# A change to a kernel

A Trainium2 kernel in raw Bass. Each change is traced through the code before it is run; then its result is given, and at the end why.

## The inputs

From the reference program:

~~~python
D_MODEL = 1024
BATCH = 1
SEQ = 256
DEPTH = 1
HEAD_DIM = 64
RWKV_HEADS = 8
RWKV_WIDTH = RWKV_HEADS * HEAD_DIM
MOBA_HEADS = 8
MOBA_WIDTH = MOBA_HEADS * HEAD_DIM
DECAY_LORA = 64
AAA_LORA = 64
GATE_LORA = 160
MOBA_BLOCK = 256
MOBA_TOPK = 3
Q_CHUNK = 64
ROT_DIM = HEAD_DIM // 4
ROPE_THETA = 500000.0
D_FF = 2816
CONV_WIDTH = 3
NORM_EPS = 1e-6
GN_EPS = 64e-5
N_BRANCH = 2
RWKV_IN = 3 * RWKV_WIDTH + DECAY_LORA + AAA_LORA + GATE_LORA
MOBA_IN = 3 * MOBA_WIDTH
GATE_IN = N_BRANCH * D_MODEL
IN_COLS = RWKV_IN + MOBA_IN + GATE_IN
DEPTH_2 = 2
CHUNK = 64
Q_BLOCK = 128
N_MIXERS = 2
N_HEADS = 16
D_ATT = N_HEADS * HEAD_DIM
SSM_GROUP = 16
D_SSM = D_MODEL
N_GROUPS = D_SSM // SSM_GROUP
STATE = 64
_FF_RAW = -(-8 * D_MODEL // 3)
D_FF_2 = -(-_FF_RAW // 256) * 256
N_FOX = (DEPTH_2 + 1) // 2
N_S5 = DEPTH_2 // 2
EPS = 1e-6
DT_MIN = 1e-3
DT_MAX = 1e-1
_drawn_inputs = setup_inputs
def setup_inputs(seed=0):
    out = dict(first_inputs(seed))
    for name, value in second_inputs(seed + 1).items():
        if name != "x":
            out[name + "_2"] = value
    return out
def setup_inputs(seed=0):
    import zlib
    import numpy as np
    out = dict(_drawn_inputs(seed))
    spreads = {}
    factors = {'w_decay_up': 5.408,
     'rwkv_ln_g': 5.681,
     'rwkv_ln_b': 4.033,
     'q_norm_g': 8.0,
     'k_norm_g': 8.0,
     'ffn_conv_b': 3.472,
     'fox_q_gain_2': 4.602,
     'fox_k_gain_2': 4.59,
     's5_lam_re_2': 8.0,
     's5_c_re_2': 2.684,
     's5_c_im_2': 2.681,
     'mix_post_gain_2': 2.981,
     'ffn_pre_gain_2': 2.71,
     'ffn_post_gain_2': 3.9}
    for name, (base, spread) in spreads.items():
        noise = np.random.default_rng([zlib.crc32(name.encode()), seed]).standard_normal(out[name].shape)
        drawn = base * np.exp(spread * noise) if base else spread * noise
        out[name] = jnp.asarray(drawn.astype(out[name].dtype))
    for name, factor in factors.items():
        out[name] = (out[name] * factor).astype(out[name].dtype)
    return out
~~~

## The kernel

This version passes the check below. Parts that the changes do not touch are left out, as marked.

~~~python
from contextlib import ExitStack
import numpy as np
import concourse.bass as bass
from concourse import mybir
ALU = mybir.AluOpType
ACT = mybir.ActivationFunctionType
F32 = mybir.dt.float32
F32R = mybir.dt.float32r
BF16 = mybir.dt.bfloat16
I32 = mybir.dt.int32
AX = mybir.AxisListType.X
P = 128
S = 256
# ... lines 14 to 55 left out
NVEC = _n
# ... lines 57 to 62 left out
NCON = _n
# ... lines 64 to 113 left out
def order_of_work():
# ... lines 115 to 145 left out
    def stream(name, nk, acts, after=None, banks=None):
# ... lines 147 to 150 left out
        def use(n, kp, j, sub, done):
# ... lines 152 to 154 left out
            emit("product", name, n, k, j, banks[j].name, acts.name, acts.k0, first, last, done,
                 both_sides(acts.tok[k])[j], banks[j].free if first else ())
# ... lines 157 to 220 left out
    def to_acts(src, ready, acts, nk, gain=None, k0=0, extra=(), kbs=None):
        for kb in kbs or range(nk // 2):
            b, p, k = bank(), new(), k0 + 2 * kb
            emit("to_acts", p, src, kb, acts.name, acts.k0 + k, gain and (gain[0], gain[1] + k), b.name, b.free,
                 [kb_of(ready[j], kb) for j in range(2)], extra)
            acts.tok[k] = acts.tok[k + 1] = ("lo_of", p, 1)
            if gain is not None:
                acts.tok[k] = ("lo_of", p, 0)
# ... lines 229 to 247 left out
    def flat(ready):
        return tuple(e for part in ready for e in part) if isinstance(ready, list) else (ready,)
# ... lines 250 to 260 left out
    def take(dst, name, j, c0, w, func, b, extra=()):
        assert norm["tok"] is not None
        emit("take", dst, name, j, c0, w, func, b.name, norm["tok"], extra)
# ... lines 264 to 292 left out
    def heads_T(src, dst, nt_, ready, gain=None, extra=(), kbs=None):
# ... lines 294 to 299 left out
        return tuple(toks)
# ... lines 301 to 352 left out
    def take_z(name, dst, w, mu0):
        tiles = [(i, min(P, w - i * P)) for i in range((w + P - 1) // P)]
        done = ()
        for kb in range(0, len(tiles), 2):
# ... lines 357 to 360 left out
            zb_free[ib] = tuple(("z", name, kb, sub) for sub in range(n))
# ... lines 362 to 461 left out
    attention("m", 8, qk_t, tuple(("take", "mv", j) for j in range(2)), fill)
# ... lines 463 to 545 left out
    def residual(stage, names, nk, acts, first, between=None):
# ... lines 547 to 549 left out
        banks = whole(stream(names[0], nk, acts))
# ... lines 551 to 554 left out
        whole(stream(names[1], nk, acts, {(0, TAIL - 1): lambda b_: add(1, 0, b_), (1, 1): lambda b_: first(),
# ... lines 556 to 562 left out
    def conv_tiles(i, n, a_dst, a_name, ca, b_dst, b_name, cb):
        held = {}
        def across(u):
            held[u] = (bank(), bank())
            for part, b, dst, name, c0 in ((0, held[u][0], a_dst, a_name, ca), (1, held[u][1], b_dst, b_name, cb)):
                b.held = True
                emit("conv_T", i, u, part, dst, name, c0, b.name, b.free)
# ... lines 570 to 608 left out
    x2_all = tuple(e for j in range(2) for c in range(2) for e in x2[j][c])
# ... lines 610 to 613 left out
    def postnorm(names, nk, acts, then=None, begun=None, beside_tail=lambda banks: None):
# ... lines 615 to 633 left out
        banks = whole(begun or stream(names[0], nk, acts))
# ... lines 635 to 638 left out
        banks = whole(stream(names[1], nk, acts, {(0, 0): beside_tail, (0, 1): biases, (0, TAIL - 1): half_way, (1, 2): lambda b_: first()}))
        take_in(1, 1, banks)
        close(1)
        gain_free[0] = tuple(("post_times", i, c, j) for c in range(2) for j in range(2))
        norm["h"] = tuple(("post", i, c, j) for c in range(2) for j in range(2))
# ... lines 644 to 671 left out
    def forget_gates():
# ... lines 673 to 678 left out
        emit("forget_mm", b.name, b.free, tuple(e for k in range(8) for e in both_sides(main.tok[k])))
# ... lines 680 to 765 left out
    fox_ready = tuple(qk_t) + (("forget_q",), ("forget_part", 2), ("chead",))
    attention("f", 16, fox_ready, tuple(("take", f"fv{c}", j) for c in range(2) for j in range(2)), step4, q_o)
# ... lines 768 to 772 left out
    x3_all = tuple(e for j in range(2) for c in range(2) for e in x3[j][c])
# ... lines 774 to 848 left out
    def drive(m_):
        bs = [bank() for _ in range(4)]
        emit("drive", m_, [b.name for b in bs], [b.free for b in bs], tuple(u_t[m_]))
# ... lines 852 to 859 left out
    def near(m_, banks):
# ... lines 861 to 881 left out
    turn(1)
    emit("s5_add", 1)
    next(g)
    turn(2)
    turn(3)
    banks = whole(g)
    for j in range(2):
        take("h", "si1", j, 512, 512, "Copy", banks[j])
    emit("s5_scan", 0)
    near(0, si_banks)
    u_t[1].extend(heads_T("h", "uT", 8, us_ready, kbs=[2, 3]))
    emit("s5_add", 2)
    emit("s5_scan", 1)
    drive(1)
    emit("s5_add", 3)
    emit("s5_states", 0)
    emit("s5_scan", 2)
    emit("s5_states", 1)
    emit("s5_scan", 3)
    emit("s5_states", 2)
    emit("s5_states", 3)
    turn(4)
    emit("s5_add", 4)
    emit("s5_far", 0, [b.name for b in y_banks[0]])
    near(1, banks)
    turn(5)
    emit("s5_add", 5)
    turn(6)
    turn(7)
    split_next()
    parts(0)
    parts(1)
    emit("s5_scan", 4)
    emit("s5_add", 6)
    emit("s5_scan", 5)
    emit("s5_add", 7)
    emit("s5_states", 4)
    split_next()
    emit("s5_scan", 6)
    emit("s5_states", 5)
    sg = [stream("sg0", 8, main, banks=si_banks)]
    next(sg[0])
    next(sg[0])
    emit("s5_scan", 7)
    emit("s5_states", 6)
    b2 = [bank() for _ in range(2)]
    for b in b2:
        b.held = True
    sg.append(stream("sg1", 8, main, banks=b2))
    next(sg[1])
    emit("s5_states", 7)
    next(sg[1])
    emit("s5_far", 1, [b.name for b in y_banks[1]])
    parts(2)
    parts(3)
    def sigmoids(c, banks):
        for j in range(2):
            emit("glu_gate", c, j, banks[j].name)
            banks[j].free = (("glu_gate", c, j),)
            banks[j].held = False
    def gated(kb):
        b = bank()
        emit("glu", kb, b.name, b.free)
        b.free = (("glu_y", kb),)
        main.tok[2 * kb] = main.tok[2 * kb + 1] = ("glu_lo", kb)
    sigmoids(0, whole(sg[0]))
    next(sg[1])
    gated(0)
    gated(1)
    sigmoids(1, whole(sg[1]))
    soon.append(lambda: (gated(2), gated(3)))
    x5, second = postnorm(["so0", "so1"], 8, main, ("ffn_pre", 8))
    x6, _ = swiglu(1, second)
    for c in range(2):
        for j in range(2):
            emit("store", c, j, x6[j][c])
    return order
class Tiles:
    pass
def place(nc, ctx):
# ... lines 962 to 980 stand in the diff
            t.bank[kind, i] = ctx.enter_context(nc.psum_tensor(f"{kind}ps{i}", [P, 512], F32))
    t.acts = {"a": (a_hi, a_lo)}
    with ExitStack() as s1:
        arena = sb("arena", [P, 101 * 256], F32, s1)
        def view(kb, n):
            at0 = int(round(kb * 256))
            return arena[:, at0:at0 + n]
        def halves(kb, n=1024):
            return view(kb, n).rearrange("p (j c) -> p j c", j=2)
        def quarters(kb, n=1024):
            return view(kb, n).rearrange("p (t s) -> p t s", t=4)
        t.yb, t.gates = halves(0), halves(4, 4096)
        t.mq, t.mk, t.mqT, t.mkT, t.mv = halves(4), halves(8), quarters(12), quarters(16), halves(20)
        t.mprob = [view(24, 384), view(25.5, 384)] + [sb(f"mprob{i}", [P, 384], F32, s1)[:, :] for i in (2, 3)]
        t.mprobT = [view(42, 384), sb("mprobT1", [P, 384], F32, s1)[:, :]]
        t.sq = view(30, 512)
        t.rt = view(32, 512).rearrange("p (a n) -> p a n", a=4)
        t.qkg = sb("qkg", [P, 4, 64], F32, s1)
        t.posi = sb("posi", [P, 2], I32, s1)
        t.rope = sb("rope", [P, 6, 2, 8], F32, s1)
        t.mrs = sb("mrs", [P, 32], F32, s1)
        t.mss = t.st[:, 8:40].rearrange("p (i j h) -> p i j h", i=2, j=2)
        t.mrr = t.mrs[:, :].rearrange("p (i j h) -> p i j h", i=2, j=2)
        t.zr, t.zk, t.zv = (quarters(52 + 4 * i) for i in range(3))
        t.lor = view(64, 768).rearrange("p (t s) -> p t s", t=3)
        t.zt = halves(67)
        t.zb = [view(kb, 514).rearrange("p (k s) -> p k s", k=2) for kb in (71, 73.25)]
        t.AR = t.h[:, :, :].rearrange("p j c -> p (j c)").rearrange("p (t c a s) -> p t c a s", t=4, c=2, a=2)
        t.btl, t.ktl = (view(kb, 1024).rearrange("p (t c s) -> p t c s", t=4, c=2) for kb in (28, 32))
        t.Vt = view(36, 1024).rearrange("p (c n) -> p c n", c=2)
        t.Bt, t.Kt = view(40, 512), view(42, 512)
        t.bon, t.gg = quarters(44), quarters(48)
        t.cs = view(76, 1032).rearrange("p (n s) -> p n s", n=8)
        t.Wp = view(80.25, 1032).rearrange("p (n s) -> p n s", n=8)
        t.Wn = view(84.5, 1024).rearrange("p (n s) -> p n s", n=8)
        t.av, t.kk, t.tm = quarters(88.5), quarters(92.5), quarters(96.5)
        t.wlora = view(36, 1024)
        t.wda, t.wgu = t.wlora[:, 0:512], t.wlora[:, 512:1024]
        t.wg2 = view(40, 512)[0:32, :]
        t.r8 = sb("r8", [8, S], F32, s1)
        t.fac = sb("fac", [P, 2, 4], F32, s1)
        t.mmx, t.mnb = sb("mmx", [P, 4, 2], F32, s1), sb("mnb", [P, 4, 2], F32, s1)
        t.msum = sb("msum", [P, 2, 8], F32, s1)
        t.wp1 = t.Wp[:, :, 1:P + 1].rearrange("p (t c) s -> p t c s", t=4)
        t.wp0 = t.Wp[:, :, 0:P].rearrange("p (t c) s -> p t c s", t=4)
        t.wn = t.Wn[:, :, :].rearrange("p (t c) s -> p t c s", t=4)
        t.Sm = view(52, 4096).rearrange("p (h a s) -> p h a s", h=8, a=4)
        t.TT = view(72, 1024).rearrange("p (h s) -> p h s", h=8)
        t.M1 = view(76, 512).rearrange("p (h s) -> p h s", h=8)
        t.Ao = [[view(kb, 512).rearrange("p (h s) -> p h s", h=4) for kb in pair] for pair in ((80, 82), (68, 70))]
        t.RU, t.U = view(84, 512), view(86, 512)
        t.S0 = view(88, 256).rearrange("p (t v) -> p t v", t=4)
# ... lines 1033 to 1039 stand in the diff
        t.aT = [sb(f"aT{i}", [P, 2, S], F32, s3) for i in range(2)]
        t.cv = [sb(f"cv{i}", [P, 2, S], F32, s3) for i in range(2)]
    t.gain = sb("gain0", [P, D])
    t.sqj = sb("sqj", [P, 512])
    with ExitStack() as s4:
        t.fq, t.fk, t.fv, t.fgt = (sb(name, [P, 2, D], F32, s4) for name in ("fq", "fk", "fv", "fgt"))
        t.wf = sb("wf", [P, 8, 16], F32, s4)
        t.wfh, t.wfl = sb("wfh", [P, 8, 8, 16], F32R, s4), sb("wfl", [P, 8, 8, 16], F32R, s4)
        t.fprob = [sb(f"fprob{i}", [P, 384], F32, s4)[:, :] for i in range(4)]
        t.fprobT = [sb(f"fprobT{i}", [P, 384], F32, s4)[:, :] for i in range(2)]
        t.fc = sb("fc", [16, 4, S], F32, s4)
        t.cqt = sb("cqt", [P, 2, 16], F32, s4)
        t.frs = sb("frs", [P, 2, 16], F32, s4)
        t.fmx, t.fnb = sb("fmx", [P, 4, 2], F32, s4), sb("fnb", [P, 4, 2], F32, s4)
        t.fgq = sb("fgq", [P, 1], F32, s4)
        t.cparts = sb("cparts", [P, S], BF16, s4)
        t.chead = sb("chead", [P, 16], BF16, s4)
        t.cone = sb("cone", [P, 16], F32, s4)
        t.fss, t.frr = sb("fss", [P, 64], F32, s4), sb("frr", [P, 64], F32, s4)
        t.fs4 = t.fss[:, :].rearrange("p (i j h) -> p i j h", i=2, j=2)
        t.fr4 = t.frr[:, :].rearrange("p (i j h) -> p i j h", i=2, j=2)
        t.fqT, t.fkT = sb("fqT", [P, 8, S], F32, s4), sb("fkT", [P, 8, S], F32, s4)
    with ExitStack() as s6:
        rot = sb("rot", [P, 4096], F32, s6)
        t.ct, t.stb = (rot[:, 2048 * i:2048 * i + 2048].rearrange("p (i j) -> p i j", i=32) for i in range(2))
        t.tmp512 = [rot[:, 512 * i:512 * i + 512] for i in range(4)]
        t.tmp1024 = [rot[:, 1024 * i:1024 * i + 1024].rearrange("p (k g) -> p k g", k=8) for i in range(4)]
        t.pr = sb("pr", [P, 16, 32], F32, s6)
        t.bt = [sb(f"bt{i}", [P, 8, 2, P], F32, s6) for i in range(4)]
        rdc = sb("rdc", [P, 1024], F32, s6)
        t.rd = [rdc[:, 512 * i:512 * i + 512] for i in range(2)]
        old = CON_AT["bones"]
        t.cc = [sb("cc0", [P, 32, 2, 16], F32, s6)] + [a.rearrange("p (i r c) -> p i r c", i=32, r=2) for a in (t.con[:, old:old + 1024], rdc[:, :])]
        t.bT = [a.rearrange("p (k r c) -> p k r c", k=2, r=2) for a in (t.con[:, old + 1024:old + 1536], t.sqj[:, :])]
        t.eye4 = t.con[:, old + 1536:old + 1568]
        t.skip = t.con[:, old + 1568:old + 1824].rearrange("p (k c) -> p k c", k=8)
# ... lines 1076 to 1084 stand in the diff
    t.sg = [t.h[:, :, 512 * i:512 * (i + 1)] for i in range(2)]
    t.src = {"x": t.x, "h": t.h, "yb": t.yb, "fq": t.fq, "fk": t.fk, "sg0": t.sg[0], "sg1": t.sg[1], "mq": t.mq, "mk": t.mk}
    t.dst = {"mq": t.mq, "mk": t.mk, "mv": t.mv, "zt": t.zt, "gates": t.gates, "at0": t.at[0], "at1": t.at[1], "sg0": t.sg[0], "sg1": t.sg[1],
             "fq": t.fq, "fk": t.fk, "fv": t.fv, "fgt": t.fgt, "h": t.h}
    t.turned = {"mqT": t.mqT, "mkT": t.mkT, "fqT": t.fqT, "fkT": t.fkT, "uT": t.uT}
    t.z = {"lor": t.lor, "zk": t.zk, "zr": t.zr, "zv": t.zv}
    return t
def vcol(t, name, i=0, rows=P):
    return t.vec[0:rows, VEC_AT[name] + i:VEC_AT[name] + i + 1]
def vcols(t, name, n):
    return t.vec[:, VEC_AT[name]:VEC_AT[name] + n]
def const(t, name, n):
    return t.con[:, CON_AT[name]:CON_AT[name] + n]
def heads(ap, n):
    return ap.rearrange("p (h d) -> p h d", h=n)
def wide(ap, n):
    return ap.unsqueeze(2).to_broadcast([ap.shape[0], ap.shape[1], n])
def by2(ap):
    return ap.rearrange("p (k s) -> p k s", k=2)
def by4(ap):
    return ap.rearrange("p (h s) -> p h s", h=4)
def over4(ap):
    return ap.unsqueeze(1).to_broadcast([P, 4, P])
def s5_unit(t, n):
    m_, q = n // 4, n % 4
    flat = t.bt[q][:, :, :, :].rearrange("p k r g -> p (k r g)")[:, 1024 * m_:1024 * m_ + 1024]
    a, b = (flat[:, 512 * i:512 * i + 512].rearrange("p (k r j) -> p k r j", k=4, r=2) for i in range(2))
    tt = slice(16 * m_ + q, 16 * m_ + q + 13, 4)
    cosines, sines = (x[:, tt, :].unsqueeze(2).to_broadcast([P, 4, 2, 64]) for x in (t.ct, t.stb))
    return a, b, flat, cosines, sines, tt
def sync_program(eng, nc, t, s, m, A, out, order):
    sp = Waiter(eng)
    do = {}
    def part(f):
        do[f.__name__] = f
        return f
    def wait_all(events):
        for e in events:
            sp.wait_ge(*m.at(*e))
    def fetch(dst, src, sem, *event):
        nc.sync.dma_start(dst, src).then_inc(m.done(sem, *event, by=16), 16)
    @part
    def ident_load():
        fetch(t.con[:, 0:P], A["ident"], s.ident, "ident")
    @part
    def vec_load():
        fetch(t.vec[:, :], A["vec"], s.con, "con")
    @part
    def x_load(c):
        cols = slice(c * 512, (c + 1) * 512)
        for j in range(2):
            fetch(t.x[:, j, cols], A["x"][j * P:(j + 1) * P, cols], s.x[c, j], "x_in", c, j)
    @part
    def tables():
        fetch(t.con[:, P:NCON], A["con"], s.tab, "con_rest")
        fetch(t.maskw[:, :], A["mask"], s.tab, "tab")
    @part
    def load(n):
        name, kp, w = SLABS[n]
        if n >= NR:
            sp.wait_ge(*m.at("slab", n - NR))
        fetch(t.raw[n % NR][:, 0:2 * w], A["w_" + name][kp], s.raw[n % NR], "raw", n)
    @part
    def moba_loads():
        fetch(t.qkg[:, :, :], A["qkg"], s.att, "gains")
        fetch(t.posi[:, :], A["posi"], s.att, "moba_in")
    @part
    def lora_loads():
        fetch(t.wlora, A["wlora"], s.lora, "wlora")
        fetch(t.wg2, A["wg2"], s.lora, "lora")
    @part
    def load_gain(i, free):
        wait_all(free)
        fetch(t.gain[:, :], A["post"][i:i + 1, :].to_broadcast([P, D]), s.gain, "post_gain", i)
    @part
    def fox_start(x2):
        wait_all(x2)
        fetch(t.wf[:, :, :], A["wf"], s.wf, "wf")
    @part
    def s5_loads(x3):
# ... lines 1165 to 1176 left out
def scalar_program(eng, nc, t, s, m, A, order):
# ... lines 1178 to 1198 left out
    def to_acts(p, src, kb, acts, k, gain, b, freed, ready, extra):
        hi = t.acts[acts][0]
# ... lines 1201 to 1205 left out
        act.wait_ge(*m.at("con"))
# ... lines 1207 to 1210 left out
    def turn_side(p, j, kb, gname, g0, b, freed, ready):
        hi = t.acts["a"][0]
# ... lines 1213 to 1218 left out
    def square_sum(r, j, waits):
        wait_all(waits)
        activate(t.h[:, j, :], t.x[:, j, :], ACT.Square, accum_out=t.st[:, j:j + 1]).then_inc(m.done(s.act_out, "square_sum", r, j), 1)
    @part
    def take(dst, name, j, c0, w, func, b, r, extra):
# ... lines 1224 to 1227 left out
        activate(t.dst[dst][:, j, c0:c0 + w], t.bank[b][:, 0:w], f, scale=t.st[:, 2 + j:3 + j]).then_inc(m.done(s.act_out, "take", name, j), 1)
# ... lines 1229 to 1361 left out
    def y_scale(kb, b, freed):
        act.wait_ge(*m.at("y", kb))
        act.wait_ge(*m.at("grp", "g3", 1))
        activate(t.acts["a"][0][:, 4 + 2 * kb:6 + 2 * kb, :], t.Y[:, 2 * kb:2 * kb + 2, :], ACT.Copy).then_inc(m.done(s.act_out, "y_hi", kb), 1)
# ... lines 1366 to 1375 left out
    def conv_hi(i, u):
        k = 4 * i + 2 * u
        act.wait_ge(*m.at("conv_gate", i, u))
        activate(t.acts["f0"][0][:, k:k + 2, :], t.cv[u][:, :, :], ACT.Copy).then_inc(m.done(s.act_out, "conv_hi", i, u), 1)
    last_square = []
    @part
    def post_square(i, name, c, j, b):
# ... lines 1383 to 1385 left out
        activate(t.sqj[:, :], t.bank[b][:, :], ACT.Square, accum_out=t.st[:, 40 + 2 * j + c:41 + 2 * j + c]).then_inc(
# ... lines 1387 to 1389 left out
    def root_table(i):
        act.wait_ge(*m.at("eps", 3))
        activate(t.st[:, 54:55], t.eps[:, 0:1], ACT.Sqrt, bias=t.eps[:, 0:1], scale=1.0).then_inc(m.done(s.act_out, "root_table", i), 1)
    @part
    def post_root(i, j):
        act.wait_ge(*m.at("post_square", i, 1, j))
        act.wait_ge(*m.at("post_bias", i, j))
        activate(t.st[:, 48 + j:49 + j], t.st[:, 41 + 2 * j:42 + 2 * j], ACT.Sqrt, bias=t.st[:, 50 + j:51 + j], scale=1.0 / D).then_inc(
# ... lines 1398 to 1424 left out
    def s5_columns(i, x3):
        if i == 0:
            act.wait_ge(*m.at("con"))
# ... lines 1428 to 1457 left out
    def c_spread(k):
        act.wait_ge(*m.at("c_power", k))
        act.wait_ge(*m.at("slab", SLABS.index(("0dn1", 5, 512))))
        for g in range(2):
            rows, cols = slice(64 * g, 64 * g + 64), slice(16 * g, 16 * g + 16)
            for m_ in range(2):
                activate(t.cp[m_][rows, :, :, k, cols], t.cc[k][rows, 16 * m_:16 * m_ + 16, :, :], ACT.Copy).then_inc(
# ... lines 1465 to 1472 left out
    def k_table(m_, b):
        act.wait_ge(*m.at("k_skip", m_))
        activate(t.near[m_][:, :, 1:3, :], by4(t.bank[b][:, :])[:, :, 32:96].rearrange("p k (d c) -> p k d c", d=2), ACT.Copy).then_inc(
# ... lines 1476 to 1485 left out
    def s5_parts(kb, b):
# ... lines 1487 to 1491 left out
        activate(t.acts["a"][0][:, 2 * kb:2 * kb + 2, :], y2, ACT.Copy).then_inc(m.done(s.act_out, "s5_hi", kb), 1)
# ... lines 1493 to 1497 left out
    def glu(kb, b, freed):
        act.wait_ge(*m.at("glu_y", kb))
        activate(t.acts["a"][0][:, 2 * kb:2 * kb + 2, :], t.uT[:, 2 * kb:2 * kb + 2, :], ACT.Copy).then_inc(m.done(s.act_out, "glu_hi", kb), 1)
# ... lines 1501 to 1503 left out
def vector_program(eng, nc, t, s, m, order):
# ... lines 1505 to 1540 left out
    def to_acts(p, src, kb, acts, k, gain, b, freed, ready, extra):
        hi, lo = t.acts[acts]
# ... lines 1543 to 1552 left out
    def turn_side(p, j, kb, gname, g0, b, freed, ready):
        hi, lo = t.acts["a"]
# ... lines 1555 to 1560 left out
    def root(r):
        for j in range(2):
            dve.wait_ge(*m.at("square_sum", r, j))
        rsqrt(t.st[:, 2:4], t.st[:, 0:2], 2, 1.0 / D, 1e-6, "root", r)
# ... lines 1565 to 1598 left out
    def head_roots(kind, i):
        dve.wait_ge(*m.at("head_sums", kind, i, 0 if kind == "m" else 1, 1))
        if kind == "m":
            rsqrt(t.mrs[:, 16 * i:16 * i + 16], t.st[:, 8 + 16 * i:24 + 16 * i], 16, 1.0 / 64, 1e-6, "head_roots", "m", i)
# ... lines 1603 to 1727 left out
    def pair_scores(c, i, banks, freed):
# ... lines 1729 to 1735 left out
        for u in range(2):
            d = t.Sm[:, 2 * i + u].rearrange("p (w a) s -> p w (a s)", w=2)
            dve.wait_ge(*m.at("pair", c, i, u))
# ... lines 1739 to 1807 left out
    def y_low(kb):
        hi, lo = t.acts["a"]
# ... lines 1810 to 1847 left out
    def conv_lo(i, u):
        hi, lo = t.acts["f0"]
# ... lines 1850 to 1861 left out
    def post_bias(i, j):
        dve.wait_ge(*m.at("post_square", i, 0, j))
        V.tensor_scalar(t.st[:, 50 + j:51 + j], t.st[:, 40 + 2 * j:41 + 2 * j], 1.0 / D, 1e-6, ALU.mult, ALU.add).then_inc(
            m.done(s.dve_out, "post_bias", i, j), 1)
    @part
    def post_root(i, j):
        a, xh, y, tt = (t.st[:, c + j:c + j + 1] for c in (44, 52, 48, 56))
        dve.wait_ge(*m.at("post_square", i, 1, j))
        V.tensor_tensor(a, t.st[:, 40 + 2 * j:41 + 2 * j], t.st[:, 41 + 2 * j:42 + 2 * j], ALU.add).then_inc(m.done(s.dve_out, "post_sum", i, j), 1)
# ... lines 1871 to 1877 left out
        V.scalar_tensor_tensor(t.st[:, 46 + j:47 + j], tt, 1.5, y, ALU.add, ALU.mult).then_inc(m.done(s.dve_out, "post_root", i, j), 1)
    @part
    def post_add(i, c, j):
# ... lines 1881 to 1883 left out
        V.scalar_tensor_tensor(xs, hs, t.st[:, 46 + j:47 + j], xs, ALU.mult, ALU.add).then_inc(m.done(s.dve_out, "post", i, c, j), 1)
    @part
    def gate_up(dst, name, up, j, c0, w, b):
# ... lines 1887 to 1889 left out
        V.scalar_tensor_tensor(d, t.bank[b][:, c0:c0 + w], t.st[:, 2 + j:3 + j], d, ALU.mult, ALU.mult).then_inc(
# ... lines 1891 to 2038 left out
    def c_power3():
# ... lines 2040 to 2050 left out
        for g in range(2):
            rows, cols = slice(64 * g, 64 * g + 64), slice(16 * g, 16 * g + 16)
            V.tensor_tensor(t.cp3[rows, :, 0, cols], re[rows], by_im[rows], ALU.add).then_inc(m.done(s.dve_out, "c3_re", g), 1)
            V.tensor_tensor(t.cp3[rows, :, 1, cols], im[rows], by_re[rows], ALU.subtract).then_inc(
# ... lines 2055 to 2074 left out
    def k_table(m_, b):
        dve.wait_ge(*m.at("k_build", 2 * m_ + 1))
        dve.wait_ge(*m.at("skip_weights"))
        V.tensor_tensor(t.near[m_][:, :, 0, :], by4(t.bank[b][:, :])[:, :, 0:32], t.skip[:, 4 * m_:4 * m_ + 4, :], ALU.add).then_inc(
# ... lines 2079 to 2105 left out
    def s5_parts(kb, b):
        hi, lo = t.acts["a"]
# ... lines 2108 to 2111 left out
    def glu(kb, b, freed):
        hi, lo = t.acts["a"]
# ... lines 2114 to 2122 left out
def gpsimd_program(eng, nc, t, s, m, order):
# ... lines 2124 to 2221 left out
    def fox_start(x2):
        wait_all(x2)
        G.memset(t.cparts[:, :], 0.0).then_inc(m.done(s.pool_out, "cparts0"), 1)
        G.tensor_tensor(t.cone[:, :], t.con[:, 0:16], t.con[:, 32:48], ALU.add).then_inc(m.done(s.pool_out, "cone"), 1)
        pool.wait_ge(*m.at("cone"))
        G.tensor_tensor(t.chead[:, :], t.cone[:, :], t.con[:, 64:80], ALU.add).then_inc(m.done(s.pool_out, "chead"), 1)
    @part
    def c_zero():
        pool.wait_ge(*m.at("slab", SLABS.index(("0dn1", 5, 512))))
        for m_ in range(2):
            for g in range(2):
                rows, cols = slice(64 * g, 64 * g + 64), slice(16 - 16 * g, 32 - 16 * g)
                pool.wait_ge(*m.last(s.pool_out))
                G.memset(t.cp[m_][rows, :, :, :, cols].rearrange("p i r k c -> p (i r k) c"), 0.0).then_inc(m.done(s.pool_out, "c_zero", m_, g), 1)
        pool.wait_ge(*m.at("c_zero", 1, 1))
    @part
    def c_power3():
        pool.wait_ge(*m.at("grp", "0dn1", 1))
        for g in range(2):
            rows, cols = slice(64 * g, 64 * g + 64), slice(16 - 16 * g, 32 - 16 * g)
            pool.wait_ge(*m.last(s.pool_out))
            G.memset(t.cp3[rows, :, :, cols], 0.0).then_inc(m.done(s.pool_out, "c3_zero", g), 1)
# ... lines 2244 to 2250 left out
    def s5_angle(g, i):
        c, st = t.ct[:, 8 * g:8 * g + 8, :], t.stb[:, 8 * g:8 * g + 8, :]
        if i == 0:
            pool.wait_ge(*m.at("b_power", 0))
            G.tensor_tensor(st, wide(t.pr[:, 13, 8 * g:8 * g + 8], 64), const(t, "iota", 64).unsqueeze(1).to_broadcast([P, 8, 64]),
                            ALU.mult).then_inc(m.done(s.pool_out, "angle", g), 1)
        elif i == 1:
            pool.wait_ge(*m.at("angle_round", g))
            G.tensor_tensor(st, st, c, ALU.subtract).then_inc(m.done(s.pool_out, "angle_rest", g), 1)
    @part
    def s5_skip():
        i4 = [t.con[:, 32 * q:32 * q + 32] for q in range(4)]
# ... lines 2263 to 2283 left out
def tensor_program(eng, nc, t, s, m, order):
# ... lines 2285 to 2293 left out
    def turn(o, i, n=P):
        return T.transpose(o, i, t.con[0:n, 0:n])
    @part
    def product(name, n, k, j, b, acts, k0, first, last, done, ready, freed):
        w, sub = SLABS[n][2], k % 2
        wh, wl = (a[:, sub * w:(sub + 1) * w] for a in (t.whi[n % NH], t.wlo[n % NR]))
        xh, xl = (a[:, k0 + k, j * P:(j + 1) * P] for a in t.acts[acts])
# ... lines 2301 to 2322 left out
    def to_acts(p, src, kb, acts, k, gain, b, freed, ready, extra):
# ... lines 2324 to 2452 left out
    def pair_scores(c, i, banks, freed):
        pe.wait_ge(*m.at("ar", 3))
        pe.wait_ge(*m.at("ktl", 3))
        for n_, keys in enumerate((t.btl, t.ktl)):
            for u in range(2):
# ... lines 2458 to 2461 left out
                if n_:
                    mm.then_inc(m.done(s.pe_side, "pair", c, i, u), 1)
# ... lines 2464 to 2594 left out
    def conv_T(i, u, which, dst, name, c0, b, freed):
        wait_all(freed)
        for sub in range(2):
            for j in range(2):
                k = c0 + (2 * u + sub) * P
# ... lines 2600 to 2603 left out
    def forget_mm(b, freed, ready):
# ... lines 2605 to 2607 left out
        o, (ah, al) = t.bank[b][:, 0:S], t.acts["a"]
# ... lines 2609 to 2615 left out
    def forget_row(b, r):
        pe.wait_ge(*m.at("root", r))
        for j in range(2):
            mm = T.matmul(t.bank[b][0:16, S + j * P:S + (j + 1) * P], t.st[:, 2 + j:3 + j].to_broadcast([P, 16]), t.con[:, 0:P], start=True, stop=True)
# ... lines 2620 to 2628 left out
    def a_rows(i, b, freed):
# ... lines 2630 to 2632 left out
        for kt in (2 * i, 2 * i + 1):
            for r in range(2):
                for q in range(4):
                    tile = 4 * kt + q
                    mm = T.matmul(t.bank[b][32 * q:32 * q + 32, 256 * (kt % 2) + P * r:256 * (kt % 2) + P * r + P],
                                  t.pr[:, 4 + r, tile:tile + 1].to_broadcast([P, 32]), t.con[:, 0:P], start=True, stop=True, tile_position=(0, 32 * q))
# ... lines 2639 to 2648 left out
    def k_build(p, b, freed):
# ... lines 2650 to 2653 left out
        for k in range(2):
            kt = 2 * p + k
            for r in range(2):
                for q in range(4):
                    mm = T.matmul(t.bank[b][32 * q:32 * q + 32, P * (kt % 4):P * (kt % 4) + 96], t.bT[p % 2][:, k, r, 32 * q:32 * q + 32],
                                  t.cp[kt // 4][:, 4 * (kt % 4) + q, r, :, :], start=(r == 0), stop=(r == 1), tile_position=(0, 32 * q))
# ... lines 2660 to 2675 left out
    def y_part(banks, kt, c0, n):
        at0 = 256 * (kt % 2) + c0
        return t.bank[banks[kt % 4 // 2]], slice(at0, at0 + n)
    @part
    def s5_near(m_, banks, freed):
# ... lines 2681 to 2683 left out
        for kt in range(4 * m_, 4 * m_ + 4):
            for lag in range(4):
                w, c0, u0, n = (t.near[m_][:, kt % 4, lag, :], 64 * lag, 0, 192 - 64 * lag) if lag < 3 else (t.skip[:, kt, :], 192, 192, 64)
                b, cols = y_part(banks, kt, c0, n)
# ... lines 2688 to 2691 left out
    def s5_far(m_, banks):
# ... lines 2693 to 2696 left out
        for kt in range(4 * m_, 4 * m_ + 4):
            for step in range(4):
                n = 64 if step == 3 else 63
                b, cols = y_part(banks, kt, 64 * step + 64 - n, n)
                for r in range(2):
                    for q in range(4):
                        c = t.cp3[:, 4 * kt + q, r, :] if step == 2 else t.cp[m_][:, 4 * (kt % 4) + q, r, (1, 2, 0, 0)[step], :]
# ... lines 2704 to 2718 left out
class Signals:
    def __init__(self, make):
        self.pe_sums, self.pe_side = make("pe_sums"), make("pe_side")
        self.act_hi, self.act_out = make("act_hi"), make("act_out")
# ... lines 2723 to 2727 left out
        self.con, self.tab, self.att, self.lora = (make(n + "_in") for n in ("con", "tab", "att", "lora"))
# ... lines 2729 to 2759 left out
def constants():
    t = np.arange(P)
    con = np.zeros((P, NCON), np.float32)
    def put(name, a):
        con[:, CON_AT[name]:CON_AT[name] + a.shape[1]] = a
# ... lines 2765 to 2782 left out
    return con, (words.view(np.uint32) >> 16).astype(np.uint16).view(np.int16)
def arrays_of(inputs):
    I = {k: np.asarray(v) for k, v in inputs.items()}
    out = {"x": np.ascontiguousarray(I["x"][0])}
    con, out["mask"] = constants()
    out["ident"], out["con"] = con[:, 0:P], con[:, P:]
# ... lines 2789 to 2802 left out
    out["vec"] = np.concatenate([cols(parts[n], k) for n, k in VEC_TILES], 1)
    rows = lambda a: np.broadcast_to(a.reshape(1, -1), (P, a.size))
    out["qkg"] = np.stack([rows(I["q_norm_g"]), rows(I["k_norm_g"]), rows(I["q_norm_g"]), rows(I["k_norm_g"])], 1)
# ... lines 2806 to 2811 left out
    out["post"] = np.stack([mp[0], fp[0], mp[1], fp[1]])
# ... lines 2813 to 2871 left out
~~~

## The check

Each version is built for the chip and then run in the instruction-level simulator with its race detector on. The run must end, and the outputs must be finite and agree with the reference within bounds. A version can fail by a data race, a semaphore race, a deadlock, NaN or inf, wrong values, a read of memory that it has not written, or a refusal by the build. The simulator fills memory that was never written with NaN and refuses most reads of bytes that still belong to an earlier tile. The race detector takes semaphore waits and drains, with what follows from them, as order. Queue order serves between TensorE's matmuls and transposes, except in the row-tile case below; on another engine it does not order a compute instruction's write after an earlier compute instruction's read, whatever the distance. It also counts as data races, when nothing orders them, two engines on one PSUM bank and 32-partition quadrant, reads included; two matmuls from different row tiles of one tiling mode into one bank and quadrant; and two Pool instructions in which different Q7 cores both read or both write the same 16 partitions, the cores being counted from each operand's start partition. A wait on an engine's compute instruction covers its earlier compute instructions. Most reads of SBUF or PSUM bytes last written under another tensor's name are refused, padding included.

## Change 1, to the kernel above

~~~diff
--- before.py
+++ after.py
@@ -962,19 +962,22 @@
     t = Tiles()
     def sb(name, shape, dt=F32, stack=ctx):
         return stack.enter_context(nc.sbuf_tensor(name, shape, dt))
+    t.st = sb("st", [P, 64])
+    t.vec = sb("vec", [P, NVEC])
     with ExitStack() as s0:
         t.raw = [sb(f"raw{i}", [P, 1024], F32, s0) for i in range(NR)]
     t.wlo = [sb(f"wlo{i}", [P, 1024], F32R) for i in range(NR)]
     t.whi = [sb(f"whi{i}", [P, 1024], F32R) for i in range(NH)]
     t.x = sb("x", [P, 2, D])
     t.h = sb("h", [P, 2, D])
-    a_hi, a_lo = sb("a_hi", [P, 8, S], F32R), sb("a_lo", [P, 8, S], F32R)
-    t.vec, t.con = sb("vec", [P, NVEC]), sb("con", [P, NCON])
+    pair = sb("a_pair", [P, 8, S, 2], F32R)
+    a_hi, a_lo = (pair[:, :, :, i] for i in range(2))
+    t.con = sb("con", [P, NCON])
     t.maskw = sb("maskw", [P, 3 * P], mybir.dt.int16)
     t.maskb = t.maskw[:, :].bitcast(BF16).rearrange("p (a s) -> p a s", a=3)
     t.eps = sb("eps", [P, 4])
-    t.st = sb("st", [P, 64])
     t.nt = sb("nt", [P, 4, 64])
+    sb("to_a_multiple_of_512", [P, 16])
     t.bank = {}
     for kind in "wt":
         for i in range(4):
@@ -1033,7 +1036,8 @@
         t.Y, t.Y2 = quarters(89), quarters(93)
         t.ua = [view(52 + 2 * i, 512) for i in range(4)]
     def hidden(name, stack):
-        t.acts[name] = (sb(name + "_hi", [P, 22, S], F32R, stack), sb(name + "_lo", [P, 22, S], F32R, stack))
+        pair = sb(name + "_pair", [P, 22, S, 2], F32R, stack)
+        t.acts[name] = tuple(pair[:, :, :, i] for i in range(2))
     with ExitStack() as s3:
         hidden("f0", s3)
         t.at = [sb(f"at{i}", [P, 2, 512], F32, s3) for i in range(2)]
@@ -1076,9 +1080,9 @@
         with ExitStack() as s5:
             hidden("f1", s5)
         over = sb("over", [P, 11264], F32, s6)
-        t.cp = [over[:, c0:c0 + 3072].rearrange("p (i r k c) -> p i r k c", i=16, r=2, k=3) for c0 in (0, 5632)]
-        t.cp3 = over[:, 3072:5120].rearrange("p (i r c) -> p i r c", i=32, r=2)
-        t.near = [over[:, c0:c0 + 384].rearrange("p (k d c) -> p k d c", k=4, d=3) for c0 in (5120, 10752)]
+        t.cp = [over[:, c0:c0 + 3072].rearrange("p (i r k c) -> p i r k c", i=16, r=2, k=3) for c0 in (0, 3072)]
+        t.cp3 = over[:, 6144:8192].rearrange("p (i r c) -> p i r c", i=32, r=2)
+        t.near = [over[:, c0:c0 + 384].rearrange("p (k d c) -> p k d c", k=4, d=3) for c0 in (8192, 10752)]
         t.uT = over[:, 8704:10752].rearrange("p (k s) -> p k s", k=8)
     with ExitStack() as s5:
         hidden("f2", s5)
~~~

### Trace

1. The hunks in diff order.
 - Hunk 1a: `t.st` and `t.vec` move ahead of `raw`, at unchanged sizes.
 - Hunk 1b: `a_hi`, `a_lo` become views of `pair`, `[P, 8, S, 2]` F32R, with index 0 or 1 of the last dim.
 - Hunk 1c: `t.con` stays in place; an unused `[P, 16]` tensor is added after `nt`.
 - Hunk 2: `hidden` gives one `[P, 22, S, 2]` pair for f0, f1 and f2 instead of two tensors.
 - Hunk 3: inside `over`, `t.cp[1]` moves from 5632 to 3072, `t.cp3` from 3072 to 6144, `t.near[0]` from 5120 to 8192. `t.cp[0]`, `t.near[1]` and `t.uT` stay.
 - No semaphore, PSUM bank or order of emitted instructions changes.

2. Moved `st` and `vec`. Could this break the sharing of bytes between `raw` and `wlo`? `raw` is entered on `s0`, which closes before `wlo` is entered. Both are NR tensors of 1024 four-byte elements, so with st and vec ahead of both, the two runs still start at one point. st and vec are entered on `ctx` and stay live. Their writers (`vec_load`, the ACT accumulators and VectorE parts such as `root` and `post_root` among them) address them by handle. Closed.

3. Space. The old a tensors take 2 × 8 × 256 × 4 = 16384 bytes; the new pair takes 8 × 256 × 2 × 4 = 16384. Each hidden set was 2 × 22528 = 45056 and is now 45056. The one addition is 64 bytes. NR, NH, NVEC and NCON are not printed, so the total cannot be formed. The tensor of 64 bytes is never read, so its unwritten state is harmless.

4. Geometry of the views. `pair[:, :, :, i]` is a partition dim, 8 (or 22) tiles at step 512, and 256 elements at step 2, starting at element i. Dim 0 still steps one row. The Trainium skill says partitions come from dim 0 alone, with later dims as element steps inside the row. For a tile k, the last address is 512k + 2·255 + i. For k = 7, i = 1 it is 3584 + 511 = 4095, the last of 4096. For k = 21 in a hidden pair it is 10752 + 511 = 11263, the last of 11264. Starts are multiples of 4 bytes. In bounds and aligned.

5. Users of the views. `xh, xl = (a[:, k0 + k, j * P:(j + 1) * P] for a in t.acts[acts])` gives 128 elements at step 2, starting at 512(k0+k) + 256j + i. For j = 1, i = 0 and k = 0 this is 256 to 510, even addresses only; xl takes the odd ones. The old j = 1 slice was tokens 128 to 255, and the new one is the same tokens. ACT writes such as `t.acts["a"][0][:, 4 + 2 * kb:6 + 2 * kb, :]` keep shape [P, 2, 256]; at kb = 1 they are tiles 6 and 7. For code that flattens tiles and tokens, the tile step 512 equals 256 × 2, so the two dims still merge into one at step 2. Shapes agree everywhere printed.

6. Is a step of 2 legal on a F32R matmul operand? The operand encoding carries a step for each dim. The skill warns of slow non-contiguous PSUM access, but these operands are in SBUF, where 16-byte lines make an 8-byte step a matter of speed. The Trainium skill does not give any unit-step rule for float32r. A builder check of that kind remains a small unknown, not a finding.

7. Interleaved writers. ACT writes hi at even words and DVE writes lo at odd words: is there a new race? The byte sets are disjoint. In the printed ACT parts, `y_hi`, `conv_hi`, `s5_hi` and `glu_hi` write only index 0. The token names (`lo_of`, `glu_lo`) show consumers waiting for the low side. The bodies that compute lo are left out, but their destinations come from `t.acts` and cannot touch hi words. An output interleaved with an input shares no element with it, so the VectorE overlap hazard does not arise.

8. Overlay of f0 on the arena. f0 covers arena bytes 0 to 45056 as before, but ACT now also writes the upper half and DVE the lower. Does ACT have an order behind the arena readers there? `conv_hi` waits for `("conv_gate", i, u)`, which follows up-products on the normalised residual, itself after the branches that consumed the arena. That dependence chain carries both engines. `gain0` and `sqj` lie on f0's first 6144 bytes. `gain` serves the post-norms, and the four rows of `post` are `mp[0], fp[0], mp[1], fp[1]`. The `load_gain` calls are not printed. The dataflow places the use of `sqj` after `x2`, and the sync program waits for `x2` in `fox_start` ahead of the first `load_gain`, hence both come after f0's products. No dependence on hi or lo being separate is visible.

9. `over`, extents in words. cp[0] is 0 to 3072 (16·2·3·32 = 3072); cp[1] 3072 to 6144; cp3 6144 to 8192 (32·2·32 = 2048); near[0] 8192 to 8576; uT 8704 to 10752; near[1] 10752 to 11136; the end is 11264. Nothing overlaps, unlike a mix of old and new offsets would.

10. `over` lies on f1's bytes: in both versions the 45056 bytes follow rot, pr, bt, rdc and cc0. The early writers are the real question. `c_spread` and `c_zero` wait only for `SLABS.index(("0dn1", 5, 512))`, while later dn1 products still read f1.
 - Before, cp[0] covered hi words 0 to 3072, hi tiles 0 to 11, and cp[1] covered lo tiles 0 to 11.
 - Slab kp 5 carries k = 10 and 11, so tiles 0 to 11 are the ones finished by then. `load` waits on the same event before refilling raw, which shares bytes with wlo, so it stands for the slab's use by the products.
 - After, tile k occupies 512k to 512k + 511. Tiles 0 to 11 are words 0 to 6143, exactly cp[0] plus cp[1].
 - Had cp[1] stayed at 5632, its end at 8704 would reach tile 16, still to be read. The move to 3072 prevents that.

11. The other `over` tensors. cp3 is now tiles 12 to 15. Its Pool half waits `("grp", "0dn1", 1)`, the end of the group; the DVE half's waits at 2040 to 2050 are left out, but before it covered hi tiles 12 to 19, so it already had to follow later products than tile 15. near[0] was hi tiles 20 and 21, the last to be multiplied, and is now in tile 16. near[1] was lo tile 20 (10752 − 5632 = 5120 = 20·256) and is now tile 21, in the same last slab kp 10. uT was lo tiles 12 to 19 and is now tiles 17 to 20. Tile 20 is new to uT, but uT is filled from `h` after the si products on the later residual, which needs dn1 complete. Closed.

12. First reads of `over`. cp is filled by `c_spread` in the diagonal columns and `c_zero` in the other ones, cp3 by `c3_re`, its pair and `c3_zero`, near by both `k_table` parts with lags 0 and 1 to 2. All go through the same views, so every read byte is written under `over`.

13. f2 covers the s6 region's first 45056 bytes as before: rot, pr, bt[0..2] and part of bt[3]. Its writes belong to `swiglu(1, second)`, after `postnorm` of the s5 output, behind `s5_far` and the glu, which come after the reads of those tables. The order survives a change of which engine writes which word.

14. Weighing. No fault is established. The riskiest access is the early `c_spread` write to the moved cp[1], closed by 12 tiles × 512 words = 6144 against the wait on slab kp 5. What remains is an unseen builder rule on strided F32R operands and 64 bytes of growth. The forecast is that the version passes.

Verdict before the run: it passes the check (chance of passing: 84 in 100).

### Result

The version passed the check. It also gave the right result on a Trainium2 chip.

## Why change 1 passed

A near version failed with a data race:

~~~text
RaceCondition: Single-core race (core 0)
WRITE(over) without proper synchronization with prior op READ(f1_pair) which is PE instruction #4101, but this WRITE is only synchronized with PE instructions through #4098.
Prior Instruction I-9841 :  PE Matmult out=[dt.float32@wps0_set+511:[[512, 128], [-1, 512]]] in=[dt.float32r@wlo3_set+511:[[1024, 128], [-1, 512]], dt.float32r@f1_pair_set+6144:[[11264, 128], [2, 128]]] start_tensor_calc=False stop_tensor_calc=False tile_size=(128, 128) tile_position=(0, 0) 
[cut]
~~~

From that version to this one:

~~~diff
--- before.py
+++ after.py
@@ -1081,7 +1081,7 @@
             hidden("f1", s5)
         over = sb("over", [P, 11264], F32, s6)
-        t.cp = [over[:, c0:c0 + 3072].rearrange("p (i r k c) -> p i r k c", i=16, r=2, k=3) for c0 in (0, 5632)]
-        t.cp3 = over[:, 3072:5120].rearrange("p (i r c) -> p i r c", i=32, r=2)
-        t.near = [over[:, c0:c0 + 384].rearrange("p (k d c) -> p k d c", k=4, d=3) for c0 in (5120, 10752)]
+        t.cp = [over[:, c0:c0 + 3072].rearrange("p (i r k c) -> p i r k c", i=16, r=2, k=3) for c0 in (0, 3072)]
+        t.cp3 = over[:, 6144:8192].rearrange("p (i r c) -> p i r c", i=32, r=2)
+        t.near = [over[:, c0:c0 + 384].rearrange("p (k d c) -> p k d c", k=4, d=3) for c0 in (8192, 10752)]
         t.uT = over[:, 8704:10752].rearrange("p (k s) -> p k s", k=8)
     with ExitStack() as s5:
~~~

The easiest place to break was the early filling of `over`, which lies on f1's bytes. `c_spread` and `c_zero` wait for `SLABS.index(("0dn1", 5, 512))`, the slab of k = 10 and 11, so writes may cover only f1 tiles 0 to 11. With `[P, 22, S, 2]` a tile spans 512 words, hi and lo together: those tiles are words 0 to 6143. The new offsets `(0, 3072)` put both `cp` tensors exactly there, and `cp3` starts at 6144.

The near version kept `(0, 5632)`, so `t.cp[1]` covered words 5632 to 8703, in tiles 11 to 16. Its message names a read of `f1_pair` at 6144 with step 2: the hi half of tile 12, j = 0, a k = 12 product. The write to `over` was synchronized with PE only through #4098, and the read is #4101. The message does not name the writing instruction, but in that layout only `cp[1]` covers word 6144, so it is likely a `c_spread` or `c_zero` write. The rule, that a write needs an order behind an earlier read on another engine, comes from the message; the tile arithmetic comes from the code.

The trace in hindsight. Step 10 decided it, and it predicted the near version's overlap. Two details are false.

Step 10 says `c_spread` and `c_zero` "wait only for" the slab: `c_spread` also waits on `("c_power", k)`, and `c_zero` on `m.last(s.pool_out)`. Neither printed wait names the later products.

Step 11 says near[1] "was lo tile 20": its 384 words, lo offsets 5120 to 5503, touched tiles 20 and 21.

The result settles the doubt about step-2 F32R operands and the 64 added bytes. Step 7's claim about the lo bodies, step 8's about `load_gain` and step 11's about the DVE half of `c_power3` rested on left-out lines; the version passed.

To carry over. When two buffers are interleaved into one, recompute which tiles each later overlay covers, and check that every overlay written early stays within the tiles that its wait has released.
